# A change to a kernel

A Trainium2 kernel in raw Bass. Each change is traced through the code before it is run; then its result is given, and at the end why.

## The inputs

From the reference program:

~~~python
D_MODEL = 1024
BATCH = 1
SEQ = 512
DEPTH = 2
GRID_W = 64
CTX_LEN = 256
EPS = 1e-6
POOL_WINDOWS = (2, 4, 8, 16)
POOL_GROUPS = len(POOL_WINDOWS)
POOL_GROUP_DIM = D_MODEL // 8
POOL_WIDTH = POOL_GROUPS * POOL_GROUP_DIM
SGU_HEADS = 4
SGU_HEAD_DIM = D_MODEL // 8
SGU_WIDTH = SGU_HEADS * SGU_HEAD_DIM
CHUNK = 128
AB_IN = 2 * POOL_WIDTH + 3 * SGU_WIDTH
AB_MIX = POOL_WIDTH + SGU_WIDTH
FNET_HEADS = 4
FNET_HEAD_DIM = D_MODEL // 8
FNET_WIDTH = FNET_HEADS * FNET_HEAD_DIM
MLA_HEADS = 8
QK_NOPE = 64
QK_ROPE = 32
V_DIM = 64
Q_LORA = D_MODEL // 4
KV_LORA = D_MODEL // 8
MLA_WIDTH = MLA_HEADS * V_DIM
CD_IN = 2 * FNET_WIDTH + Q_LORA + KV_LORA + QK_ROPE + MLA_WIDTH
CD_MIX = FNET_WIDTH + MLA_WIDTH
ROPE_AXIS = QK_ROPE // 2
ROPE_BASE = 10000.0
Q_BLOCK = 128
ALPHA = (2 * DEPTH) ** 0.25
BETA = (8 * DEPTH) ** -0.25
N_EVEN = (DEPTH + 1) // 2
N_ODD = DEPTH // 2
CHUNK_2 = 64
HEAD_DIM = 64
N_HEADS_TOTAL = D_MODEL // HEAD_DIM
N_HEADS_B = N_HEADS_TOTAL // 4
def setup_inputs(seed=0):
    out = dict(first_inputs(seed))
    for name, value in second_inputs(seed + 1).items():
        if name != "x":
            out[name + "_2"] = value
    return out
def setup_inputs(seed=0):
    import zlib
    import numpy as np
    out = dict(_drawn_inputs(seed))
    spreads = {}
    factors = {'ctx': 8.0,
     'c_ctx': 5.279,
     'ab_b_mod': 8.0,
     'ab_pool_scale': 8.0,
     'ab_sgu_b': 8.0,
     'cd_b_mod': 8.0,
     'cd_q_norm': 8.0,
     'cd_kv_norm': 8.0,
     'cd_w_q_up': 6.632,
     'diff_lambda_k1_2': 8.0,
     'rel_bias_2': 2.681}
    for name, (base, spread) in spreads.items():
        noise = np.random.default_rng([zlib.crc32(name.encode()), seed]).standard_normal(out[name].shape)
        drawn = base * np.exp(spread * noise) if base else spread * noise
        out[name] = __import__('jax').numpy.asarray(drawn.astype(out[name].dtype))
    for name, factor in factors.items():
        out[name] = (out[name] * factor).astype(out[name].dtype)
    return out
~~~

## The kernel

This version passes the check below. Parts that the changes do not touch are left out, as marked.

~~~python
from contextlib import ExitStack
import math
import numpy as np
import concourse.bass as bass
from concourse import mybir
F32 = mybir.dt.float32
F32R = mybir.dt.float32r
ACT = mybir.ActivationFunctionType
ALU = mybir.AluOpType
AX = mybir.AxisListType
P = 128
D = 1024
KT = D // P
L = 512
LC = 256
LA = L + LC
NT = L // P
NC = LC // P
BANK = 512
# ... lines 20 to 30 left out
CW = 256
# ... lines 32 to 44 left out
              (("C", 2), ((2176, P), (2560, P))), (("B", 1), ((1280, P), (1536, P))), (("A", 2), ((256, P), (640, P)))]
ROPE_AT, ZERO_AT = (2, 0, 3, 1), (None, 1, 2, 0)
CD_PIECES = {n: divmod(i, 4) for i, n in enumerate((4, 6, 7, 8, 10, 12, 14, 15, 21, 22, 23, 24, 26, 27, 28, 30))}
LATE_MOD = [("ab_w_mod", c0) for c0 in range(2 * D, 3 * D, CW)] + [("cd_w_mod", c0) for c0 in range(0, 3 * D, CW)]
# ... lines 49 to 57 stand in the diff
    for _j in range(2):
        for _r in range(2):
            AB_STEPS.append(("group", _ch, _j, _r))
            if _ch < 2:
                AB_STEPS.append(("mod", 14 + 4 * _ch + 2 * _j + _r))
            if _ch == 2 and _r == 0:
                AB_STEPS.append(("mod", 22 + _j))
# ... lines 65 to 71 left out
    def __init__(self, sem, step=1):
        self.sem, self.step, self.count, self.values = sem, step, 0, {}
    def mark(self, event):
        self.count += self.step
        self.values[event] = self.count
        return self.sem, self.step
# ... lines 78 to 86 left out
class Ring:
    def __init__(self, slots):
        self.slots, self.at = list(slots), 0
    def take(self):
        self.at += 1
        return self.slots[(self.at - 1) % len(self.slots)]
    def take_pair(self):
        if self.at % 2:
            self.take()
        b = self.take()
        self.take()
        return b
def weight_plan():
    plan, number = [], {}
    def add(key, *what):
        number[key] = len(plan)
        plan.append(what)
    for ch in (6, 7, 0, 1, 2, 3, 4, 5, 8, 9):
# ... lines 105 to 107 left out
    for ch, (c0, n) in enumerate(CD_CHUNKS):
# ... lines 109 to 126 left out
def mix_order():
# ... lines 128 to 130 left out
    def run(step, needs, *work):
        order.append(step)
        at = due(needs)
        for engine, us, event in work:
# ... lines 135 to 250 left out
PLAN, CHUNK = weight_plan()
# ... lines 252 to 255 left out
def build(nc, A, out):
# ... lines 257 to 261 left out
    with ctx:
        signals = []
        def signal(name, step=1):
# ... lines 265 to 267 left out
        x_landed, ctx_landed = [signal(f"x_landed_{i}", 16) for i in range(NT)], signal("ctx_landed", 16)
        raw_landed = [signal(f"raw_landed_{i}", 16) for i in range(2)]
        mod_landed = [signal(f"mod_w_landed_{i}", 16) for i in range(8)]
# ... lines 271 to 279 left out
        psum_full = signal("psum_full")
        w_hi_made, silu_c_made, mod_row_made = signal("w_hi_made"), signal("silu_c_made"), signal("mod_row_made")
        scaled_act, h_hi_made, ab_kept = signal("scaled_by_act"), signal("h_hi_made"), signal("ab_kept")
# ... lines 283 to 292 left out
        cols_made, mod_made, w_lo_made = signal("cols_made"), signal("mod_made"), signal("w_lo_made")
        scale_made, part_made, h_lo_made = signal("one_plus_scale_made"), signal("scaled_by_dve"), signal("h_lo_made")
# ... lines 295 to 305 left out
        bank_of, freed = {}, {}
        psum = ctx.enter_context(nc.psum_tensor("psum", [P, 8 * BANK], F32))
        def bank(b, n=BANK, off=0):
            return psum[:, b * BANK + off:b * BANK + off + n]
        def full(event, n=BANK, off=0):
            return bank(bank_of.get(event, 0), n, off)
        def rows(event, p0, p1, n=BANK, off=0):
            b = bank_of.get(event, 0)
            return psum[p0:p1, b * BANK + off:b * BANK + off + n]
        raw = [sb(ctx, "raw", [P, 2048]) for _ in range(2)]
        w_split = [(sb(ctx, "w_hi", [P, 2048], F32R), sb(ctx, "w_lo", [P, 2048], F32R)) for _ in range(2)]
        X = sb(ctx, "X", [P, NT, D])
# ... lines 318 to 321 left out
        main_hi = sb(ctx, "h_hi", [P, KT, L], F32R)
        main_lo = sb(ctx, "h_lo", [P, KT, L], F32R)
        cols = sb(ctx, "cols", [P, NVEC])
        ident = sb(ctx, "ident", [P, P])
# ... lines 326 to 344 left out
        mod_sum = sb(first, "mod_sum", [P, 2])
        mod_ab = sb(first, "mod", [P, 24, 2])
        mod_cd = sb(first, "mod_odd", [P, 24, 2])
        scale1 = sb(first, "one_plus_scale", [P, KT, 2])
        scale_odd, shift_odd = (sb(first, n, [P, KT, 2]) for n in ("one_plus_scale_odd", "shift_odd"))
        gate_rows = sb(first, "gate_rows", [P, 2, D])
        mod_row = [sb(first, "mod_row", [96, CW]) for _ in range(2)]
        ctx_scope, ab = ExitStack(), ExitStack()
        CTX = sb(ctx_scope, "CTX", [P, NC, D])
        mod_scope = ExitStack()
        mod_w = [sb(mod_scope, "mod_w", [P, KT, CW]) for _ in range(8)]
# ... lines 356 to 366 left out
        sgu_w = v_norm[:, 5, :].rearrange("p (h j) -> p h j", h=4)
        sgu_wT = sb(ab, "sgu_wT", [P, 4, P])
        sgu_b = sb(ab, "sgu_b", [P, 4, P])
        late_w = [t[:, 0:3, :].rearrange("p a b -> p (a b)")[:, 0:KT * CW].rearrange("p (k n) -> p k n", n=CW) for t in (u_gated, silu_ga)]
# ... lines 371 to 450 left out
        def tokens(h, k, off, n):
            return h[0][:, k, off:off + n] if off < L else h[1][:, k, off - L:off - L + n]
        h_hi, h_lo = (main_hi, ctx_hi), (main_lo, ctx_lo)
# ... lines 454 to 465 left out
        def weights(key):
            nk, n = shape_of(CHUNK[key])
            return [t[:, 0:nk * n].rearrange("p (k n) -> p k n", k=nk) for t in split_tiles(key)]
# ... lines 469 to 479 left out
        def stat(kind, i, a, b):
            t, width, base, n = {"rms": (stats, 3, 0, 4), "turn": (stats, 3, 12, 4), "v": (stats_first, 9, 0, 24),
                                 "ln": (stats_first, 16, 0, 10), "latent": (stats_first, 2, 160, 10), "mla": (stats_first, 4, 180, 16),
                                 "band": (stats_mix, 3, 0, 24), "diff": (stats_mix, 7, 72, 16), "ob": (stats_mix, 8, 184, 4)}[kind]
            return t[:, base + width * (i % n) + a:base + width * (i % n) + b]
        def v_stat(t, a):
# ... lines 486 to 494 stand in the diff
            work_order += [(("lnw", *which) if step == "norm" else ("xo", which[1])) + (h,) for h in range(2)]
        work_order += [("ct", c, h) for c in range(NC) for h in range(2)]
        work_order += [("q", t) for t in range(NT)] + [("kv", t) for t in range(6)]
        work_order += [("gate_cd", 0), ("gate_cd", 1), ("rope", "kr"), ("rope", 0), ("rope", 1)] + [("fnet", g) for g in range(4)]
        work_order += [("attn", t) for t in range(NT)] + [("lnw", "cd", t, h) for t in range(NT) for h in range(2)]
        work_number = {event: i for i, event in enumerate(work_order)}
        def work_tile(event):
            return work[work_number[event] % 3]
        def work_free(event):
            i = work_number[event] - 3
            if i < 0:
                return consts_set["half"]
            was = work_order[i]
            if was[0] in ("gate", "gate_cd"):
                return psum_full[was]
            if was[0] == "gb":
                return u_gated_made[was]
            if was[0] == "lnw":
                return residual[was]
            if was[0] in ("q", "kv"):
                return psum_full[was[0] + "t", was[1]]
            if was[0] == "rope":
                return rope_step[was]
            return h_lo_made[was]
# ... lines 519 to 521 left out
        def sync_program(sp):
            loaded = [0]
            def raws_to(end):
                while loaded[0] < min(end + 1, len(PLAN)):
                    c = loaded[0]
                    name, layer, kind, c0, n, _ = PLAN[c]
                    nk, width = shape_of(c)
                    if kind == "rows":
                        src = A[name][layer][c0:c0 + 2 * P, :]
                    elif kind == "pieces":
                        src = A[name][layer][:, c0[-1][0]:c0[-1][0] + c0[-1][1]]
                    else:
                        src = A[name][layer][:, c0:c0 + n]
                    dst = raw[c % 2][:, 0:nk * width].rearrange("p (k n) -> p k n", k=nk)
                    if c > 1:
                        before = key_of[c - 2]
                        if before[0] == "mod":
                            sp.wait_ge(*psum_full["modp", before[1]])
                        else:
                            sp.wait_ge(*w_lo_made[before])
                    if kind == "pieces" and len(c0) == 2:
                        first_piece = A[name][layer][:, c0[0][0]:c0[0][0] + P]
                        sp.dma_start(dst[:, :, 0:P], first_piece.rearrange("(k p) n -> p k n", p=P)).then_inc(*raw_landed[c % 2].mark(("first", c)))
                        dst = dst[:, :, P:CW]
                    sp.dma_start(dst, src.rearrange("(k p) n -> p k n", p=P)).then_inc(*raw_landed[c % 2].mark(c))
                    loaded[0] += 1
            def mod_chunk(w, c0):
                return A[w][0][:, c0:c0 + CW].rearrange("(k p) n -> p k n", p=P)
            for name, k in VECS:
                src = A[name]
                while len(src.shape) > 1:
# ... lines 553 to 565 stand in the diff
                before = {14: 12, 15: 14}.get(m, m - 3)
                sp.wait_ge(*psum_full["modp", 8 + before if m > 2 else 7])
                w, c0 = LATE_MOD[m]
                sp.dma_start(late_w[s], mod_chunk(w, c0)).then_inc(*late_landed[s].mark(m))
# ... lines 570 to 577 stand in the diff
            raws_to(3)
            for m in range(3, 8):
                late(m)
            raws_to(4)
            late(8)
            late(9)
# ... lines 584 to 597 left out
            sp.wait_ge(*h_lo_made["sgu", 3, 1])
            sp.dma_start(ab_g[:, :], A["ab_ln_g"][0].partition_broadcast(P)).then_inc(*g_row_landed.mark("ab"))
            sp.dma_start(ab_b[:, :], A["ab_ln_b"][0].partition_broadcast(P)).then_inc(*b_row_landed.mark("ab"))
            raws_to(CHUNK["cd_in", 0] + 5)
            sp.wait_ge(*ln_made["ab_x", NT - 1])
            sp.dma_start(dft_d[:, :], A["k_dft_d"]).then_inc(*dft_d_landed.mark("all"))
            sp.dma_start(dft_l[:, :, :, :], A["k_dft_l"].rearrange("(t p) s l -> p t s l", p=P)).then_inc(*dft_l_landed.mark("all"))
            q_heads = A["cd_w_q_up"][0].rearrange("(k p) (h c) -> k p h c", p=P, c=QK)
            kv_heads = A["cd_w_kv_up"][0].rearrange("p (h c) -> p h c", c=P)
            sp.wait_ge(*swap_zeroed["all"])
            for i in range(4):
                if i == 2:
                    raws_to(CHUNK["cd_in", 0] + 6)
                at = rows_of(i)
                for k in range(2):
                    sp.dma_start(q_turn[:, k, :, ROPE_AT[i], :], q_heads[k][:, i::4, NOPE:QK]).then_inc(*mla_landed.mark("q_rope"))
                sp.dma_start(rope_c[at, :], A["k_rope_cos"][NOPE:QK, :]).then_inc(*mla_landed.mark("rope"))
                sp.dma_start(rope_s[at, :], A["k_rope_sin"][NOPE:QK, :]).then_inc(*mla_landed.mark("rope"))
                sp.dma_start(swap[at, at], A["k_rope_swap"][NOPE:QK, NOPE:QK]).then_inc(*mla_landed.mark("rope"))
# ... lines 617 to 620 left out
            sp.dma_start(v_up[:, :].rearrange("p (h c) -> p h c", c=64), kv_heads[:, :, NOPE:P]).then_inc(*mla_landed.mark("all"))
            raws_to(CHUNK["cd", 0] + 5)
            sp.wait_ge(*h_lo_made["attn", NT - 1])
# ... lines 624 to 635 left out
            for layer in range(DEPTH):
                for s in (("ffn", 1, layer), ("mix", layer), ("ffn", 2, layer)):
                    begin = CHUNK["mix_in", layer, 0] if s[0] == "mix" else CHUNK["gate", s[1], layer, 0]
# ... lines 639 to 642 left out
                    if s[0] == "mix":
# ... lines 644 to 656 left out
                        sp.wait_ge(*weighed["sum", s, 4 * NT - 1])
# ... lines 658 to 660 left out
            for t in range(NT):
                sp.wait_ge(*residual["x", before, t])
                sp.dma_start(out[0, t * P:(t + 1) * P, :], X[:, t, :]).then_inc(*stored.mark("all"))
            sp.wait_ge(*stored["all"])
        def tensor_program(pe):
            holder = {}
            rot = Ring(range(8))
            def claim(b, event):
                if b in holder:
                    pe.wait_ge(*freed.get(holder[b], (psum_full.sem, 1)))
                holder[b] = event
                bank_of[event] = b
                return b
            def done(m, event):
                m.then_inc(*psum_full.mark(event))
            def mm(o, lhsT, rhs, start, stop):
                return pe.matmul(o, lhsT, rhs, start=start, stop=stop, skip_group_check=True)
            def mm3(o, st_hi, st_lo, mv_hi, mv_lo, start, stop):
                mm(o, st_hi, mv_hi, start, False)
                mm(o, st_hi, mv_lo, False, False)
                return mm(o, st_lo, mv_hi, False, stop)
            def begin(key):
                pe.wait_ge(*w_lo_made[key])
                return weights(key)
            def end(key):
                psum_full.values["used", key] = psum_full.count
            def project(event, w, j, n, hi, lo, off, width, ring):
                b = claim(ring.take(), event)
                for k in range(KT):
                    m = mm3(psum[0:n, b * BANK:b * BANK + width], w[0][:, k, j:j + n], w[1][:, k, j:j + n],
                            tokens(hi, k, off, width), tokens(lo, k, off, width), k == 0, k == KT - 1)
                done(m, event)
            def project_tokens(event, w, n, hi, lo, t, ring):
                b = claim(ring.take(), event)
                for k in range(KT):
# ... lines 696 to 716 stand in the diff
                    b = claim(banks[h] if banks else rot.take(), (kind, t, h))
                    for k in range(4):
                        m = pe.transpose(bank(b, P, k * P), src[:, (4 * h + k) * P:(4 * h + k + 1) * P], ident[:, :])
                    done(m, (kind, t, h))
            def gate_row(event):
                b = claim(rot.take(), event)
# ... lines 723 to 745 left out
            def down(s, nk, hi, lo, ready, follow):
# ... lines 747 to 754 left out
                for i in range(NT):
                    order = last if i or chunks == TAIL else [last[0], last[2], last[3], last[1]]
                    for n, c in enumerate(order):
# ... lines 758 to 766 left out
                        if i == NT - 1:
                            end((s, c))
                    if i and follow:
                        follow(i - 1)
                rot.at = 0
# ... lines 772 to 784 stand in the diff
                    mod_turn(open_turn.pop())
            def late_product(n, w):
                mod_product(n, w)
                close_turn()
                open_turn.append(n)
            for step in AB_STEPS:
# ... lines 791 to 802 stand in the diff
                    m = step[1] - 8
                    s = m % 3 if m < 14 else 0
                    pe.wait_ge(*late_landed[s][m])
                    late_product(8 + m, late_w[s])
                elif kind == "sgu_w":
                    b = claim(rot.take(), "sgu_w")
                    pe.wait_ge(*sgu_w_landed["all"])
                    for h in range(4):
                        m = pe.transpose(bank(b, P, h * P), sgu_w[:, h, :], ident[:, :])
                    done(m, "sgu_w")
                elif kind == "group":
                    _, ch, j, r = step
                    w = begin(("ab_in", ch)) if j == r == 0 else weights(("ab_in", ch))
                    project(("ab", ch, j, r), w, j * P, P, h_hi, h_lo, *RANGES[r], rot)
                    if (ch, j, r) == (2, 1, 1):
                        close_turn()
                elif kind == "gate":
                    gate_row(("gate", step[1], step[2]))
                elif kind == "end":
                    end(("ab_in", step[1]))
            mid = Ring([4, 5, 6, 7])
            def pool_group(g, r):
                off, n = RANGES[r]
                b = claim(mid.take(), ("pool", g, r))
                done(mm(bank(b, n), pool_w[:, g, :], pooled_in[:, g, PAD_OFF[r]:PAD_OFF[r] + n], True, True), ("pool", g, r))
            def sgu_group(hd, r):
                off, n = RANGES[r]
                b = claim(mid.take(), ("sgu", hd, r))
# ... lines 831 to 833 left out
            def ab_ready(k):
                pe.wait_ge(*h_lo_made[("pool", k, 0) if k < 4 else ("sgu", k - 4, 0)])
# ... lines 836 to 854 left out
            pe.wait_ge(*pool_w_landed["all"])
# ... lines 856 to 859 left out
            for c in range(2):
# ... lines 861 to 863 left out
                if c == 0:
                    pe.wait_ge(*sgu_w_turned["all"])
# ... lines 866 to 1219 left out
        def scalar_program(act):
            def spare_free(key):
                s = key[0]
                if s == "ab_out":
                    act.wait_ge(*h_lo_made["pool", 3, 1])
# ... lines 1225 to 1227 left out
                elif s[0] == "mix":
                    act.wait_ge(*h_lo_made["stick", s, 2])
                else:
                    act.wait_ge(*psum_full["chunk", s, 2 * (slot_of[key] - 2) + 1])
            def split_hi(key):
# ... lines 1233 to 1239 left out
                act.activation(split_tiles(key)[0][:, 0:nk * n], raw[c % 2][:, 0:nk * n], ACT.Copy).then_inc(*w_hi_made.mark(key))
            def split_at(c):
                if c < len(PLAN) and PLAN[c][5]:
                    split_hi(key_of[c])
            def split_piece(c, i):
# ... lines 1245 to 1248 left out
                at = slice(i * BANK, (i + 1) * BANK)
                act.activation(split_tiles(key)[0][:, at], raw[CHUNK[key] % 2][:, at], ACT.Copy).then_inc(*w_hi_made.mark((key, i)))
            def copy(o, event, src, kept, name=None, func=ACT.Copy, **kw):
                act.wait_ge(*psum_full[event])
                act.activation(o, src, func, **kw).then_inc(*kept.mark(name or event))
                freed[event] = kept[name or event]
            for name in ("c", "c_ctx"):
                if name == "c":
                    act.wait_ge(*cols_made["all"])
# ... lines 1258 to 1267 stand in the diff
                act.wait_ge(*work_free(event))
                act.wait_ge(*psum_full[event])
                for k in range(4):
                    m = act.activation(wv[:, k, :], full(event, P, k * P), ACT.Identity, scale=scale[:, k:k + 1], bias=shift[:, k:k + 1])
                    if k == 3:
                        m.then_inc(*scaled_act.mark(event))
                freed[event] = scaled_act[event]
                act.wait_ge(*scaled_act[event])
                act.activation(tokens(hi, slice(0, 4), off, P), wv, ACT.Copy).then_inc(*h_hi_made.mark(event))
                event = (kind, t, 1)
                wv = work_tile(event)[:, :].rearrange("p (k n) -> p k n", k=4)
                act.wait_ge(*part_made["sum", event])
                act.activation(tokens(hi, slice(4, 8), off, P), wv, ACT.Copy).then_inc(*h_hi_made.mark(event))
            def split_hi_of(event, o, src, ready):
                act.wait_ge(*ready)
                act.activation(o, src, ACT.Copy).then_inc(*h_hi_made.mark(event))
            def gate_copy(event, s, h):
                copy(gate_rows[:, s, h * BANK:(h + 1) * BANK], event, full(event), gate_row_made)
            def normalize(s, t, tile):
                act.wait_ge(*residual["ln_bias", s, t])
                i = {"ab_x": 0, "ab_c": 4, "cd": 6}[s] + t
                act.activation(tile, tile, ACT.Identity, scale=stat("ln", i, 14, 15), bias=stat("ln", i, 15, 16)).then_inc(*normed.mark((s, t)))
            def turn_square(s, t):
# ... lines 1291 to 1293 left out
                act.activation(wide[1][:, :], X[:, t, :], ACT.Square, scale=D ** -0.5,
                               accum_out=stat("turn", t, 0, 1)).then_inc(*squared.mark(("turn", s, t)))
            def turn_hi(s, t):
                for h in range(2):
                    event = ("rt", s, t, h)
                    act.wait_ge(*psum_full[event])
                    act.activation(main_hi[:, 4 * h:4 * h + 4, t * P:(t + 1) * P], full(event).rearrange("p (k n) -> p k n", k=4),
                                   ACT.Copy).then_inc(*h_hi_made.mark(event))
# ... lines 1302 to 1308 left out
            def down(s, nk, sink, more=True):
# ... lines 1310 to 1316 left out
                for i in range(NT):
# ... lines 1318 to 1322 left out
                    if more and i:
                        turn_hi(s, i - 1)
                    if s == "cd":
# ... lines 1326 to 1342 stand in the diff
                    mod_copy(step[1])
                elif kind == "gate":
                    gate_copy(step, step[1], step[2])
                elif kind == "group":
# ... lines 1347 to 1349 left out
                    if ch < 2:
                        if ch == j == r == 0:
                            act.wait_ge(*zeroed["all"])
# ... lines 1353 to 1357 left out
                    else:
                        act.wait_ge(*work_free(("gb", ch, j, r)))
# ... lines 1360 to 1369 left out
            for step, s, i in AB_TAIL:
# ... lines 1371 to 1374 left out
                elif s == "ab_x":
                    if i == 0:
                        act.wait_ge(*scale_made["cd"])
# ... lines 1378 to 1380 left out
            for ch in range(8):
                if ch:
                    split_at(CHUNK["cd_in", ch] + 1)
                if ch == 4:
                    for t in range(NT):
                        event = ("q", t)
                        act.wait_ge(*work_free(event))
                        act.wait_ge(*psum_full[event])
                        act.activation(work_tile(event)[:, 0:256], full(event, 256), ACT.Square, accum_out=stat("latent", t, 0, 1)).then_inc(*squared.mark(event))
# ... lines 1390 to 1418 left out
            for hd in range(4):
# ... lines 1420 to 1423 left out
                if hd == 1:
                    act.wait_ge(*rope_step["rope", "kr"])
                    for i in range(4):
                        at = rows_of(i)
# ... lines 1428 to 1522 left out
            def mixing(layer, before):
                s = ("mix", layer)
                def put(c0, half_, off, n):
                    dst, scale = feature[c0]
# ... lines 1527 to 1627 left out
        def vector_program(dve):
# ... lines 1629 to 1635 left out
            def split_at(c):
                if c < len(PLAN) and PLAN[c][5]:
                    split_lo(key_of[c])
            def split_piece(c, i):
                key = ("cd", c)
                hi, lo = split_tiles(key)
                at = slice(i * BANK, (i + 1) * BANK)
# ... lines 1643 to 1645 left out
            def split_lo_of(event, o, src, hi):
                dve.wait_ge(*h_hi_made[event])
                dve.tensor_tensor(o, src, hi.bitcast(F32), ALU.subtract).then_inc(*h_lo_made.mark(event))
# ... lines 1649 to 1654 left out
            dve.tensor_tensor(mod_sum[:, :], mod_sum[:, :], ident[:, 64:66], ALU.add).then_inc(*mod_sum_made.mark("all"))
# ... lines 1656 to 1658 left out
            def mod_turn(n):
                dst, name, ch = mods(n)
                event = ("modt", n)
                if n == 0:
                    dve.wait_ge(*cols_made["all"])
                dve.wait_ge(*psum_full[event])
                dve.tensor_tensor(dst[:, 2 * ch:2 * ch + 2, :], full(event, 4).rearrange("p (j s) -> p j s", s=2),
                                  col(name, 2 * ch, 2).unsqueeze(2).broadcast_to([P, 2, 2]), ALU.add).then_inc(*mod_made.mark(n))
                freed[event] = mod_made[n]
            def turn(kind, t, hi, lo, off, scale, shift):
                event = (kind, t, 1)
                wv = work_tile(event)[:, :].rearrange("p (k n) -> p k n", k=4)
                dve.wait_ge(*work_free(event))
                dve.wait_ge(*psum_full[event])
                for k in range(4):
                    m = dve.tensor_scalar(wv[:, k, :], full(event, P, k * P), scale[:, 4 + k:5 + k], shift[:, 4 + k:5 + k], ALU.mult, ALU.add)
                m.then_inc(*part_made.mark(("sum", event)))
                freed[event] = part_made["sum", event]
                dve.wait_ge(*part_made["sum", event])
                for h in range(2):
                    event = (kind, t, h)
                    ks = slice(4 * h, 4 * h + 4)
                    split_lo_of(event, tokens(lo, ks, off, P), work_tile(event)[:, :].rearrange("p (k n) -> p k n", k=4), tokens(hi, ks, off, P))
# ... lines 1682 to 1686 left out
            def layer_norm(s, t, tile, grow, g_row):
# ... lines 1688 to 1712 left out
                if s == "cd":
# ... lines 1714 to 1720 left out
                    dve.scalar_tensor_tensor(out=tile, in0=tile, scalar=stat("ln", i, 14, 15), in1=cd_b[:, :], op0=ALU.mult,
                                             op1=ALU.add).then_inc(*ln_put.mark(t))
# ... lines 1723 to 1726 left out
            def turn_scale(s, t):
                if t == 0:
                    dve.wait_ge(*pre_g_landed[s])
                dve.wait_ge(*rsqrt_made["turn", s, t])
                dve.scalar_tensor_tensor(out=wide[1][:, :], in0=X[:, t, :], scalar=stat("turn", t, 2, 3), in1=pre_g[:, :], op0=ALU.mult,
                                         op1=ALU.mult).then_inc(*residual.mark(("scaled", s, t)))
            def turn_lo(s, t):
                for h in range(2):
                    event = ("rt", s, t, h)
                    ks, at = slice(4 * h, 4 * h + 4), slice(t * P, (t + 1) * P)
                    split_lo_of(event, main_lo[:, ks, at], full(event).rearrange("p (k n) -> p k n", k=4), main_hi[:, ks, at])
                    freed[event] = h_lo_made[event]
            def residual_add(s, t):
# ... lines 1740 to 1748 left out
                dve.tensor_tensor(X[:, t, :], X[:, t, :], w[:, :], ALU.add).then_inc(*residual.mark(("x", s, t)))
            def down(s, nk, sink, more=True):
# ... lines 1751 to 1757 left out
                for i in range(NT):
                    if more and i:
                        turn_lo(s, i - 1)
                    sink(i)
                    if more and i < NT - 1:
                        turn_scale(s, i)
# ... lines 1764 to 1778 stand in the diff
                m.then_inc(*v_stats.mark((t, 0)))
                dve.wait_ge(*v_stats[t, 0])
                for i in heads:
                    m = dve.bn_aggr(stat("v", i, 6, 8), stat("v", i, 0, 6))
                m.then_inc(*v_stats.mark((t, 1)))
                dve.wait_ge(*v_stats[t, 1])
                bias_variance(("v", t), v_stat(t, 7), 1.0)
                dve.wait_ge(*rsqrt_made["v", t])
                for hd, i, ps in zip(range(4), heads, places):
                    m = dve.tensor_scalar(v_norm[:, t, hd * P:(hd + 1) * P], ps, stat("v", i, 6, 7), stat("v", i, 8, 9), ALU.subtract, ALU.mult)
                m.then_inc(*v_normed.mark(t))
                freed["v", 6, t] = freed["v", 7, t] = v_normed[t]
            last_mod = [None]
            for step in AB_STEPS:
# ... lines 1793 to 1802 stand in the diff
                elif kind == "split":
                    split_at(CHUNK["ab_in", step[1]])
                elif kind == "mod":
                    if last_mod[0]:
                        mod_turn(last_mod[0])
                    last_mod[0] = step[1]
                elif kind == "sgu_w":
                    dve.wait_ge(*psum_full["sgu_w"])
                    dve.tensor_copy(sgu_wT[:, :, :].rearrange("p h i -> p (h i)"), full("sgu_w")).then_inc(*sgu_w_turned.mark("all"))
                    freed["sgu_w"] = sgu_w_turned["all"]
                elif kind == "gate":
                    _, s, h = step
                    if s == h == 0:
                        dve.wait_ge(*mod_made[11])
                    gate_diags(step, mod_ab, h, s)
                elif kind == "group":
# ... lines 1819 to 1822 left out
                    if ch > 7:
                        event, g = ("gb", ch, j, r), 2 * (ch % 2) + j
                        dve.wait_ge(*gb_silu["ab", ch, j, r])
# ... lines 1826 to 1828 left out
            def mid_product(event):
# ... lines 1830 to 1832 left out
                dve.wait_ge(*work_free(event))
                dve.wait_ge(*psum_full[event])
                if kind == "pool":
                    dve.scalar_tensor_tensor(out=w, in0=full(event, n), scalar=col("ab_pool_scale", g), in1=silu_ga[:, g, off:off + n],
                                             op0=ALU.mult, op1=ALU.mult).then_inc(*part_made.mark(event))
                    freed[event] = part_made[event]
                    return
                dve.tensor_tensor(w.rearrange("p (q i) -> p q i", i=P), full(event, n).rearrange("p (q i) -> p q i", i=P),
                                  sgu_b[:, g, :].unsqueeze(1).broadcast_to([P, n // P, P]), ALU.add).then_inc(*part_made.mark(("biased", event)))
                freed[event] = part_made["biased", event]
                dve.wait_ge(*part_made["biased", event])
                dve.tensor_tensor(w, w, u_gated[:, g, off:off + n], ALU.mult).then_inc(*part_made.mark(event))
# ... lines 1845 to 1849 left out
            for n, event in enumerate(AB_MID):
                if event == ("sgu", 0, 0):
                    split_at(CHUNK["ab_out", 1])
                    dve.wait_ge(*u_gated_made["gb", 9, 1, 1])
                    dve.wait_ge(*sgu_b_landed["all"])
# ... lines 1855 to 1959 left out
            def pair_ropes(p):
                if p > 1:
                    dve.wait_ge(*psum_full["scores", 2 * p - 3, NT - 1, 0])
                for hd in (2 * p, 2 * p + 1):
                    at = rows_of(hd)
# ... lines 1965 to 2052 left out
            def mixing(layer, before):
# ... lines 2054 to 2068 left out
                for step in MIX_ORDER:
# ... lines 2070 to 2078 left out
                    elif kind == "band_scores":
                        _, i, h, t = step
                        width, near = (t + 1) * P, min((t + 1) * P, 256)
# ... lines 2082 to 2163 left out
                    elif kind == "assemble_norm":
# ... lines 2165 to 2174 left out
                        dve.tensor_reduce(stat("ob", t, 0, 4), squares.rearrange("p (h c) -> p h c", h=4), AX.X,
                                          ALU.add).then_inc(*ob_step.mark(("squares", s, t)))
                        dve.wait_ge(*ob_step["squares", s, t])
                        bias_variance(("ob", s, t), stat("ob", t, 0, 4), 1.0 / 64)
                    elif kind == "assemble_turn":
# ... lines 2180 to 2184 left out
                        dve.tensor_tensor(ov, ov, sub_g[:, :].unsqueeze(1).broadcast_to([P, 4, 64]), ALU.mult).then_inc(*ob_step.mark(("done", s, t)))
                        for part, (k0, k1) in enumerate(((0, 3), (3, 5))):
                            event, n, at = ("ot", s, t, part), k1 - k0, slice(t * P, (t + 1) * P)
# ... lines 2188 to 2207 left out
        def gpsimd_program(pool):
            def rsqrt(event, o, a, n):
                pool.wait_ge(*biased[event])
                pool.tensor_tensor(o, a, half[:, 0:n], ALU.pow).then_inc(*rsqrt_made.mark(event))
            pool.memset(ones[:, :], 1.0).then_inc(*consts_set.mark("ones"))
            pool.memset(half[:, :], -0.5).then_inc(*consts_set.mark("half"))
            pool.wait_ge(*consts_set["half"])
            pool.wait_ge(*psum_full["modp", 7])
            pool.memset(pooled_in[:, :, :], 0.0).then_inc(*zeroed.mark("all"))
            for t in range(6):
                rsqrt(("v", t), v_stat(t, 8), v_stat(t, 7), 4)
            for g, window in enumerate(POOL_WINDOWS):
                pool.wait_ge(*count_landed[g])
                pool.wait_ge(*ab_kept["ab", 1, 1, 1])
                if g:
                    pool.wait_ge(*pooled[g - 1])
                src, width, span, side = pooled_in[:, g, :], LA + 3 * HALO, 1, 0
                while span < window:
                    width -= span
                    dst = sums[:, side, :]
                    pool.tensor_tensor(dst[:, 0:width], src[:, 0:width], src[:, span:span + width], ALU.add).then_inc(*pooled.mark(("sum", g, span)))
                    pool.wait_ge(*pooled["sum", g, span])
# ... lines 2230 to 2241 left out
            pool.wait_ge(*psum_full["y", "ab_c", NC - 1])
            pool.memset(swap[:, :], 0.0).then_inc(*swap_zeroed.mark("all"))
# ... lines 2244 to 2258 left out
            def mean_rsqrt(event, kind, t, weight=1.0):
                pool.wait_ge(*squared[event])
                pool.tensor_scalar(stat(kind, t, 1, 2), stat(kind, t, 0, 1), 1.0 / weight ** 2, EPS / weight ** 2, ALU.mult,
                                   ALU.add).then_inc(*pool_biased.mark(event))
# ... lines 2263 to 2311 left out
def shape_constants():
# ... lines 2313 to 2330 left out
    rows = []
# ... lines 2332 to 2363 left out
~~~

## The check

Each version is built for the chip and then run in the instruction-level simulator with its race detector on. The run must end, and the outputs must be finite and agree with the reference within bounds. A version can fail by a data race, a semaphore race, a deadlock, NaN or inf, wrong values, a read of memory that it has not written, or a refusal by the build. The simulator fills memory that was never written with NaN and refuses most reads of bytes that still belong to an earlier tile.

## Change 1, to the kernel above

~~~diff
--- before.py
+++ after.py
@@ -49,9 +49,9 @@
 TAIL = 4
 STARTS = {0: 0, 1: 512, 3: 896, 2: 1024}
 SW = 1280
-AB_STEPS = [("turn", 0), ("turn", 1), ("v", 6, 0), ("v", 7, 0), ("turn", 2), ("mod", 8), ("v", 6, 1), ("v", 7, 1), ("turn", 3), ("mod", 9),
-            ("v", 6, 2), ("v", 7, 2), ("turn", 4), ("mod", 10), ("v", 6, 3), ("v", 7, 3), ("turn", 5), ("mod", 11), ("sgu_w",),
-            ("v", 6, 4), ("v", 6, 5), ("end", 6), ("split", 0), ("mod", 12), ("v", 7, 4), ("v", 7, 5), ("end", 7), ("mod", 13)]
+MOD_FIRST = (0, 4, 1, 5, 2, 6, 3, 7)
+AB_STEPS = [("turn", 5), ("mod", 8), ("v", 6, 4), ("v", 7, 4), ("vn", 0), ("mod", 9), ("v", 6, 5), ("end", 6), ("split", 0), ("sgu_w",),
+            ("vn", 1), ("mod", 10), ("v", 7, 5), ("end", 7), ("vn", 2), ("vn", 3), ("mod", 11), ("mod", 12), ("mod", 13)]
 for _i, _ch in enumerate((0, 1, 2, 3, 4, 5, 8, 9)):
     if _ch < 9:
         AB_STEPS.append(("split", (1, 2, 3, 4, 5, 8, 9)[_i]))
@@ -486,9 +486,13 @@
             return stats_first[:, 36 * t:36 * t + 36].rearrange("p (h n) -> p h n", n=9)[:, :, a]
         def rows_of(hd):
             return slice(32 * ROPE_AT[hd % 4], 32 * ROPE_AT[hd % 4] + 32)
+        def v_place(ch, t):
+            return CW if ch == 7 and t < NT else 0
+        def mod_turn_of(n):
+            return MOD_FIRST.index(n) if n < 8 else n
         def mods(n):
             return (mod_ab, "ab_b_mod", n) if n < 12 else (mod_cd, "cd_b_mod", n - 12)
-        work_order = [("xt", t, h) for t in range(NT + NC) for h in range(2)]
+        work_order = [("xs", p, j) for p in range(4) for j in range(2)] + [("xt", t, h) for t in range(NT, NT + NC) for h in range(2)]
         work_order += [("gate", s, h) for s in range(2) for h in range(2)]
         work_order += [("gb", ch, j, r) for ch in (8, 9) for j in range(2) for r in range(2)] + AB_MID
         for step, *which in AB_TAIL:
@@ -553,13 +557,12 @@
                     src = src.rearrange("a b -> (a b)") if len(src.shape) == 2 else src.rearrange("a b c -> (a b c)")
                 sp.dma_start(vec_rows[VOFF[name]:VOFF[name] + k, :], src.rearrange("(k p) -> k p", p=P)).then_inc(*vecs_landed.mark(name))
             sp.dma_start(ident[:, :], A["k_ident"]).then_inc(*ident_landed.mark("all"))
-            for n in range(8):
-                sp.dma_start(mod_w[n][:, :, :], mod_chunk("ab_w_mod", n * CW)).then_inc(*mod_landed[n].mark(n))
             for t in range(NT):
                 sp.dma_start(X[:, t, :], A["x"][0, t * P:(t + 1) * P, :]).then_inc(*x_landed[t].mark("all"))
-                if t == 1:
-                    raws_to(0)
-            raws_to(1)
+            for n in MOD_FIRST:
+                sp.dma_start(mod_w[n][:, :, :], mod_chunk("ab_w_mod", n * CW)).then_inc(*mod_landed[n].mark(n))
+                if n == 4:
+                    raws_to(1)
             sp.dma_start(CTX[:, :, :], A["ctx"][0].rearrange("(t p) d -> p t d", p=P)).then_inc(*ctx_landed.mark("all"))
             def late(m):
                 s = m % 3 if m < 14 else 0
@@ -570,8 +573,10 @@
             def inv_count(g):
                 sp.wait_ge(*(pooled[g - 1] if g else psum_full["modp", 8 + 11]))
                 sp.dma_start(inv_cnt[:, :], A["k_inv_count"][g].partition_broadcast(P)).then_inc(*count_landed.mark(g))
-            for m in range(3):
-                late(m)
+            late(0)
+            late(1)
+            raws_to(2)
+            late(2)
             sp.dma_start(sgu_w[:, :, :], A["ab_sgu_w"][0].rearrange("h i j -> i h j")).then_inc(*sgu_w_landed.mark("all"))
             sp.dma_start(pool_w[:, :, :], A["ab_pool_w"][0].rearrange("g c d -> c g d")).then_inc(*pool_w_landed.mark("all"))
             sp.dma_start(sgu_b[:, :, :], A["ab_sgu_b"][0].partition_broadcast(P)).then_inc(*sgu_b_landed.mark("all"))
@@ -696,21 +701,21 @@
                     m = mm3(bank(b, n), tokens(hi, k, t * P, P), tokens(lo, k, t * P, P), w[0][:, k, :], w[1][:, k, :],
                             k == 0, k == KT - 1)
                 done(m, event)
-            def mod_product(n, w):
+            def mod_product(n, w, b=None):
                 event = ("modp", n)
-                b = claim(rot.take(), event)
+                b = claim(rot.take() if b is None else b, event)
                 for k in range(KT):
                     p0 = 32 * (k % 3)
                     m = mm(psum[p0:p0 + 32, b * BANK:b * BANK + CW], silu_c[:, k, :], w[:, k, :], k < 3, k > KT - 4)
                 done(m, event)
-            def mod_turn(n):
+            def mod_turn(n, b=None):
                 event = ("modt", n)
-                b = claim(rot.take(), event)
+                b = claim(rot.take() if b is None else b, event)
                 if n == 0:
                     pe.wait_ge(*mod_sum_made["all"])
                 pe.wait_ge(*mod_row_made[n])
                 for j in range(2):
-                    m = mm(bank(b, 2, 2 * j), mod_row[n % 2][:, j * P:(j + 1) * P], mod_sum[0:96, :], True, True)
+                    m = mm(bank(b, 2, 2 * j), mod_row[mod_turn_of(n) % 2][:, j * P:(j + 1) * P], mod_sum[0:96, :], True, True)
                 done(m, event)
             def turn(kind, t, src, banks=None):
                 for h in range(2):
@@ -772,13 +777,52 @@
             pe.wait_ge(*vecs_landed[VECS[-1][0]])
             pe.wait_ge(*ident_landed["all"])
             done(pe.transpose(bank(claim(0, "vecs"), NVEC), vec_rows[:, :], ident[0:NVEC, 0:NVEC]), "vecs")
+            def features(p):
+                for j in range(2):
+                    b = claim(6 + j, ("xs", p, j))
+                    for t in range(NT):
+                        if p == 0:
+                            pe.wait_ge(*x_landed[t]["all"])
+                        m = pe.transpose(bank(b, P, t * P), X[:, t, (2 * p + j) * P:(2 * p + j + 1) * P], ident[:, :])
+                    done(m, ("xs", p, j))
+            def first_mods(p):
+                for n in (p, p + 4):
+                    pe.wait_ge(*mod_landed[n][n])
+                    mod_product(n, mod_w[n], 4 + n // 4)
+                for n in (p, p + 4):
+                    mod_turn(n, 4 + n // 4)
+            def values_of(p):
+                pe.wait_ge(*h_lo_made["xs", p, 1])
+                for ch in (6, 7) if p == 0 else (None,):
+                    if ch:
+                        begin(("ab_in", ch))
+                    for t in range(NT):
+                        if p == 0 and ch == 6:
+                            claim(t, ("v", 7, t))
+                        for c in (ch,) if ch else (6, 7):
+                            w = weights(("ab_in", c))
+                            for k in (2 * p, 2 * p + 1):
+                                m = mm3(bank(t, CW, v_place(c, t)), tokens(h_hi, k, t * P, P), tokens(h_lo, k, t * P, P), w[0][:, k, :],
+                                        w[1][:, k, :], k == 0, k == KT - 1)
+                        if p == 3:
+                            done(m, ("v", 7, t))
+                            bank_of["v", 6, t] = t
             pe.wait_ge(*silu_c_made["c_ctx"])
-            for n in range(8):
-                pe.wait_ge(*mod_landed[n][n])
-                mod_product(n, mod_w[n])
-                if n:
-                    mod_turn(n - 1)
-            mod_turn(7)
+            features(0)
+            first_mods(0)
+            features(1)
+            values_of(0)
+            first_mods(1)
+            first_mods(2)
+            features(2)
+            values_of(1)
+            first_mods(3)
+            features(3)
+            values_of(2)
+            pe.wait_ge(*ctx_landed["all"])
+            turn("xt", 4, CTX[:, 0, :], (4, 5))
+            values_of(3)
+            rot.at = 6
             open_turn = []
             def close_turn():
                 if open_turn:
@@ -791,12 +835,9 @@
                 kind = step[0]
                 if kind == "turn":
                     t = step[1]
-                    pe.wait_ge(*(x_landed[t] if t < NT else ctx_landed)["all"])
-                    turn("xt", t, X[:, t, :] if t < NT else CTX[:, t - NT, :])
+                    turn("xt", t, CTX[:, t - NT, :])
                 elif kind == "v":
                     _, ch, t = step
-                    if t == 0:
-                        begin(("ab_in", ch))
                     pe.wait_ge(*h_lo_made["xt", t, 1])
                     project_tokens(("v", ch, t), weights(("ab_in", ch)), CW, h_hi, h_lo, t, rot)
                 elif kind == "mod":
@@ -1258,10 +1299,11 @@
                     act.wait_ge(*silu_zeroed["all"])
                 act.activation(silu_c[:, :, int(name == "c_ctx")], col(name, 0, 8), ACT.Silu).then_inc(*silu_c_made.mark(name))
             def mod_copy(n):
-                if n > 1:
-                    act.wait_ge(*psum_full["modt", n - 2])
+                i = mod_turn_of(n)
+                if i > 1:
+                    act.wait_ge(*psum_full["modt", i - 2 if i > 9 else MOD_FIRST[i - 2]])
                 event = ("modp", n)
-                copy(mod_row[n % 2][:, :], event, rows(event, 0, 96, CW), mod_row_made, n)
+                copy(mod_row[i % 2][:, :], event, rows(event, 0, 96, CW), mod_row_made, n)
             def turn(kind, t, hi, off, scale, shift):
                 event = (kind, t, 0)
                 wv = work_tile(event)[:, :].rearrange("p (k n) -> p k n", k=4)
@@ -1326,17 +1368,33 @@
                         sink(i)
                     if more and i < NT - 1:
                         turn_square(s, i)
-            for n in range(8):
-                mod_copy(n)
-            act.wait_ge(*scale_made["ab"])
+            def features(p):
+                event, k = ("xs", p, 0), 2 * p
+                w = work_tile(event)
+                act.wait_ge(*work_free(event))
+                act.wait_ge(*scale_made["ab", p])
+                act.wait_ge(*psum_full[event])
+                act.activation(w[:, :], full(event), ACT.Identity, scale=scale1[:, k, 0:1], bias=mod_ab[:, k, 0:1]).then_inc(*scaled_act.mark(event))
+                freed[event] = scaled_act[event]
+                act.wait_ge(*scaled_act[event])
+                act.activation(main_hi[:, k, :], w[:, :], ACT.Copy).then_inc(*h_hi_made.mark(event))
+                event = ("xs", p, 1)
+                act.wait_ge(*part_made["sum", event])
+                act.activation(main_hi[:, k + 1, :], work_tile(event)[:, :], ACT.Copy).then_inc(*h_hi_made.mark(event))
+            for p in range(4):
+                mod_copy(p)
+                mod_copy(p + 4)
+                if p == 0:
+                    split_at(CHUNK["ab_in", 6])
+                features(p)
+                if p == 0:
+                    split_at(CHUNK["ab_in", 7])
+            turn("xt", 4, h_hi, L, scale1[:, :, 1], mod_ab[:, 0:8, 1])
             for step in AB_STEPS:
                 kind = step[0]
                 if kind == "turn":
                     t = step[1]
-                    turn("xt", t, h_hi, t * P, scale1[:, :, int(t >= NT)], mod_ab[:, 0:8, int(t >= NT)])
-                    if t == 0:
-                        split_at(CHUNK["ab_in", 6])
-                        split_at(CHUNK["ab_in", 7])
+                    turn("xt", t, h_hi, t * P, scale1[:, :, 1], mod_ab[:, 0:8, 1])
                 elif kind == "split":
                     split_at(CHUNK["ab_in", step[1]])
                 elif kind == "mod":
@@ -1764,15 +1822,33 @@
                     if i == NT - 2:
                         split_at(first_chunk + chunks)
                         split_at(first_chunk + chunks + 1)
-            for n in range(8):
-                mod_turn(n)
-            dve.wait_ge(*mod_made[7])
-            dve.tensor_scalar(scale1[:, :, :], mod_ab[:, 8:16, :], 1.0, None, ALU.add).then_inc(*scale_made.mark("ab"))
-            dve.wait_ge(*scale_made["ab"])
+            def features(p):
+                for n in (p, p + 4):
+                    mod_turn(n)
+                dve.wait_ge(*mod_made[p + 4])
+                dve.tensor_scalar(scale1[:, 2 * p:2 * p + 2, :], mod_ab[:, 8 + 2 * p:10 + 2 * p, :], 1.0, None, ALU.add).then_inc(*scale_made.mark(("ab", p)))
+                event, k = ("xs", p, 1), 2 * p + 1
+                w = work_tile(event)
+                dve.wait_ge(*work_free(event))
+                dve.wait_ge(*psum_full[event])
+                dve.wait_ge(*scale_made["ab", p])
+                dve.tensor_scalar(w[:, :], full(event), scale1[:, k, 0:1], mod_ab[:, k, 0:1], ALU.mult, ALU.add).then_inc(*part_made.mark(("sum", event)))
+                freed[event] = part_made["sum", event]
+                if p == 0:
+                    split_at(CHUNK["ab_in", 6])
+                dve.wait_ge(*part_made["sum", event])
+                for j in range(2):
+                    split_lo_of(("xs", p, j), main_lo[:, 2 * p + j, :], work_tile(("xs", p, j))[:, :], main_hi[:, 2 * p + j, :])
+                if p == 0:
+                    split_at(CHUNK["ab_in", 7])
+            for p in range(4):
+                features(p)
+            turn("xt", 4, h_hi, h_lo, L, scale1[:, :, 1], mod_ab[:, 0:8, 1])
             def v_norms(t):
                 heads = [4 * t + hd for hd in range(4)]
-                places = [full(("v", 6 + hd // 2, t), P, hd % 2 * P) for hd in range(4)]
-                dve.wait_ge(*psum_full["v", 6, t])
+                places = [full(("v", 6 + hd // 2, t), P, hd % 2 * P + v_place(6 + hd // 2, t)) for hd in range(4)]
+                if t >= NT:
+                    dve.wait_ge(*psum_full["v", 6, t])
                 dve.wait_ge(*psum_full["v", 7, t])
                 for i, ps in zip(heads, places):
                     m = dve.bn_stats(stat("v", i, 0, 6), ps)
@@ -1793,10 +1869,9 @@
                 kind = step[0]
                 if kind == "turn":
                     t = step[1]
-                    turn("xt", t, h_hi, h_lo, t * P if t < NT else L + (t - NT) * P, scale1[:, :, int(t >= NT)], mod_ab[:, 0:8, int(t >= NT)])
-                    if t == 0:
-                        split_at(CHUNK["ab_in", 6])
-                        split_at(CHUNK["ab_in", 7])
+                    turn("xt", t, h_hi, h_lo, L + (t - NT) * P, scale1[:, :, 1], mod_ab[:, 0:8, 1])
+                elif kind == "vn":
+                    v_norms(step[1])
                 elif kind == "v":
                     if step[1] == 7:
                         v_norms(step[2])
~~~

### Trace

**1. The diff, hunk by hunk.**
- `AB_STEPS` is rewritten and now begins `("turn", 5), ("mod", 8), ("v", 6, 4), ("v", 7, 4), ("vn", 0)`. `MOD_FIRST` is new.
- `v_place`, `mod_turn_of` and a new head of `work_order` (eight `xs` events, then `xt` 4 and 5) are added.
- Sync: X loads first, then `mod_w` in `MOD_FIRST` order with `raws_to(1)` inside. `raws_to(2)` is added between late loads.
- PE: `mod_product` and `mod_turn` take a bank. `features` uses banks 6 and 7, `first_mods` banks 4 and 5, `values_of` banks 0 to 3. Then `turn("xt", 4, ..., (4, 5))` and `rot.at = 6`.
- ACT: `mod_copy` is reindexed, `features` is added, and the splits of chunks 6 and 7 move.
- DVE: `features` is added, `scale_made` becomes per pair, `v_norms` reads two halves of a bank, and a `vn` step is added.

**2. `MOD_FIRST` and the two `mod_row` slots.** ACT copies in the order 0, 4, 1, 5, 2, 6, 3, 7, so i runs 0 to 7. At i=2 (n=1) it writes slot 0 after `modt` of `MOD_FIRST[0]`=0. At i=7 (n=7), slot 1 waits for `modt` 6. At i=8 it waits for `MOD_FIRST[6]`=3, and at i=10 for `modt` 8. Each is the slot's previous reader, and PE's `mod_row[mod_turn_of(n) % 2]` picks the same slot.

**3. Do the `xs` work tiles and per-pair scales have writers before readers?** There are three tiles. `xs 1 1` is number 3 on tile 0, and `work_free` returns `h_lo_made["xs", 0, 0]`. `xt 4 0` is number 8, after number 5, `xs 2 1`. ACT's first use waits `scale_made["ab", p]`, which DVE marks after waiting `mod_made[p + 4]`. The semaphore count for n=p is lower, so the shift columns are covered too.

**4. Could the feature phase hang?** `features(1)` on PE claims bank 6, freed by `scaled_act` of `xs 0 0`. That needs `scale_made["ab", 0]`, whose `modt` 0 and 4 PE has already issued in `first_mods(0)`. `values_of(0)` waits `h_lo_made["xs", 0, 1]`. DVE reaches it after `split_at` of chunk 6, whose high half ACT makes before its `features(0)`. `first_mods(2)` claims bank 4 from `modt` 1, freed by DVE's `mod_made[1]` at the head of its `features(1)`. No cycle appears among these printed waits.

**5. Accumulation in banks 0 to 3.** `v_place(6, t)` is 0 and `v_place(7, t)` is 256, so for t < 4 both channels share one 2 KiB bank, on all four quadrants. The flag is `k == 0`. For t=0:
- p=0, ch 6: k=0 starts, k=1 adds into columns 0..255.
- p=0, ch 7: k=0 starts in columns 256..511 of the same bank.

The Trainium skill's PSUM page says a `first_mm` matmul clears the written bits of the whole 2 KiB bank on the quadrants written, while the data stays. Columns 0..255 then have clear bits. At p=1, ch 6, k=2, the first product `mm(o, st_hi, mv_hi, start, False)` has start false and meets clear bits, so it overwrites. The sum for channel 6 keeps k=2..7 and loses k=0 and 1. `skip_group_check=True` is passed in `mm`, and the page says no error is raised. Channel 7 is intact, since nothing starts in the bank after it. This is a certain arithmetic fault for the first two heads of the four main token tiles, provided the run ends.

**6. Which banks do the first `AB_STEPS` take on PE?** `rot.at = 6`, and `Ring.take` returns `slots[(at - 1) % 8]` after incrementing.
- `("turn", 5)`: banks 6 and 7, last held by `xs 3 0` and `xs 3 1`, freed in `features(3)`.
- `("mod", 8)`: bank 0, held by `("v", 7, 0)` since `values_of(0)`.
- `("v", 6, 4)`: bank 1, held by `("v", 7, 1)`; no `modt` lies between because `open_turn` is empty at the first `close_turn`.
- `("v", 7, 4)`: `modt` 8 is deferred to the next late product, so this is bank 2, held by `("v", 7, 2)`.

`claim` waits `freed[("v", 7, 0)]`, set by `freed["v", 6, t] = freed["v", 7, t] = v_normed[t]` in `v_norms(0)`. PE therefore stands at `mod 8` until `v_norms(0)` finishes.

**7. When does DVE run `v_norms(0)`?** Its loop walks the same `AB_STEPS`. `turn 5` proceeds from PE's transposes. `mod 8` only sets `last_mod`. `("v", 6, 4)` does nothing. `("v", 7, 4)` calls `v_norms(4)` at once, whose first lines are `if t >= NT: dve.wait_ge(*psum_full["v", 6, t])` and `dve.wait_ge(*psum_full["v", 7, t])`. `("vn", 0)` comes after it.

So DVE waits for PE's `v 6 4`, which PE issues only after `mod 8`, and `mod 8` waits for `v_norms(0)`, which DVE issues only after that wait. Each queue issues its waits in its own order, so the cycle holds on every schedule. Could bank 0 be released elsewhere? The printed `freed` assignment for `("v", 7, t)` is the one in `v_norms`, and `v_normed[0]` is marked on its last `tensor_scalar`.

**8. Does GpSimd agree with the new order?** It still runs `for t in range(6): rsqrt(("v", t), ...)`, and each call waits `biased[event]`. DVE now orders tiles 4, 0, 5-or-1 and so on: `v_norms(4)` precedes `v_norms(0)` and itself waits `rsqrt_made["v", 4]`. GpSimd reaches t=4 only after t=0, and tile 0's bias comes after `v_norms(4)` on DVE. This is a second, independent cycle. Even free banks would leave DVE stuck at tile 4.

**9. Remaining places.** `late(0)` waits `psum_full["modp", 7]`, and 7 is still the last of the eight products, so loads over old operands keep their order. `raws_to(2)` waits `w_lo_made` of plan chunk 0, `("ab_in", 6)`, made in `features(0)`. The dropped `begin` for the `v` step is covered by `begin` in `values_of(0)`. X is fully awaited at p=0 in PE's `features`. The new `[P, 512]` operands have one PSUM input each, legal on ACT and DVE. The waits inside `split_hi` are left out, so nothing rests on them.

**10. Weighing.** Three certain faults stand: the bank cycle at `mod 8`, the GpSimd order cycle, and the lost partial sums of channel 6. The overwrite occurs earlier in time but is silent until outputs are compared, and the run cannot end. The forecast is a hang: PE on `v_normed[0]`, DVE on `psum_full["v", 6, 4]`, GpSimd on `biased["v", 0]`.

Verdict before the run: it deadlocks (chance of passing: 2 in 100).

### Result

The version deadlocked.

~~~text
DeadlockException: Deadlock detected!
simulate(): machine quiescent with 44 timeline(s) still parked — deadlock:
  core 0 I-15927: parked on SemWait { wait: SyncWait { sync_type: semaphore, id: 136, ant_name: Some("psum_full"), wait_mode: sem_ge_imm, wait_value: Some(34), wait_reg: None }, receive_overhead_ns: 8 }
  core 0 I-18828: parked on SemWait { wait: SyncWait { sync_type: semaphore, id: 136, ant_name: Some("psum_full"), wait_mode: sem_ge_imm, wait_value: Some(35), wait_reg: None }, receive_overhead_ns: 11 }
  core 0 I-22426: parked on SemWait { wait: SyncWait { sync_type: semaphore, id: 180, ant_name: Some("variance_biased"), wait_mode: sem_ge_imm, wait_value: Some(2), wait_reg: None }, receive_overhead_ns: 35 }
  core 0 I-91: parked on SemWait { wait: SyncWait { sync_type: semaphore, id: 136, ant_name: Some("psum_full"), wait_mode: sem_ge_imm, wait_value: Some(34), wait_reg: None }, receive_overhead_ns: 0 }
[cut]
~~~

## Trying a fix

Steps 5 to 8 found it. `psum_full` 34 is `("modp", 8)`, 35 is `("v", 6, 4)`, and `variance_biased` 2 is `biased["v", 0]`, behind tile 4's 1. The message is cut before its other waits. Tiles 0 to 3 must be normalized first; channel 7 must not start the shared bank.

~~~diff
--- before.py
+++ after.py
@@ -51,6 +51,6 @@
 SW = 1280
 MOD_FIRST = (0, 4, 1, 5, 2, 6, 3, 7)
-AB_STEPS = [("turn", 5), ("mod", 8), ("v", 6, 4), ("v", 7, 4), ("vn", 0), ("mod", 9), ("v", 6, 5), ("end", 6), ("split", 0), ("sgu_w",),
-            ("vn", 1), ("mod", 10), ("v", 7, 5), ("end", 7), ("vn", 2), ("vn", 3), ("mod", 11), ("mod", 12), ("mod", 13)]
+AB_STEPS = [("turn", 5), ("vn", 0), ("vn", 1), ("vn", 2), ("vn", 3), ("mod", 8), ("v", 6, 4), ("v", 7, 4), ("mod", 9), ("v", 6, 5),
+            ("end", 6), ("split", 0), ("sgu_w",), ("mod", 10), ("v", 7, 5), ("end", 7), ("mod", 11), ("mod", 12), ("mod", 13)]
 for _i, _ch in enumerate((0, 1, 2, 3, 4, 5, 8, 9)):
     if _ch < 9:
@@ -804,5 +804,5 @@
                             for k in (2 * p, 2 * p + 1):
                                 m = mm3(bank(t, CW, v_place(c, t)), tokens(h_hi, k, t * P, P), tokens(h_lo, k, t * P, P), w[0][:, k, :],
-                                        w[1][:, k, :], k == 0, k == KT - 1)
+                                        w[1][:, k, :], k == 0 and c == 6, k == KT - 1)
                         if p == 3:
                             done(m, ("v", 7, t))
~~~

DVE normalizes 0 to 5 in GpSimd's order, and each of the first four needs only products already issued by `values_of(3)`, so banks 0 to 3 come free. Channel 6 clears each bank's bits once; channel 7's first product then overwrites its clear half, and both sums keep all eight k. PE's order and bank sequence are unchanged. The remaining risk is a fault in left-out waits that the hang hid; the printed waits past `("mod", 8)` show no cycle. Chance of passing: 85 in 100.

The patched version passed the check.

The run passed with both hunks together, so the hang is gone. Neither hunk was tested alone, and the patched version was not run on a chip. The patch cures both wait cycles and the lost partial sums. It gives up the change's interleaving of the normalizations of tiles 0 to 3 with the late products. Another place to mend is the order of GpSimd's `for t in range(6)` together with PE's bank choice.

## Why change 1 failed

The deciding rule comes from the code: each engine's stream meets its waits in issue order. Before the change, DVE called `v_norms` only at the `("v", 7, t)` steps, in rising order of tile. That matched GpSimd's `for t in range(6)`, and each call needed only products issued before it. Each `v` product also claimed its own bank, so no other sum's start could clear its bits. A chip would hang too.

The trace in hindsight. The forecast was right. Steps 6 and 7 decided it. Step 8's order of tile 4 before tile 0 fits the message, though the run stopped before its cycle could close, and "tiles 4, 0, 5-or-1" leaves the third place open: `("vn", 1)` precedes `("v", 7, 5)`, so the order is 4, 0, 1, 5, 2, 3. Its cycle is unaffected.

Step 5's loss follows from the PSUM page's whole-bank clearing. Its effect on the outputs was not run, since the deadlock came first. Step 9's chunk 0 key rests partly on left-out lines.

To carry over. When a step list shared by several engines is reordered, list for each engine the order in which it waits and marks, including a helper engine with its own fixed loop, and recompute which event holds every bank that a rotating ring claims next.
